# A change to a kernel

A Trainium2 kernel in raw Bass. Each change is traced through the code before it is run; then its result is given, and at the end why.

## The inputs

From the reference program:

~~~python
D_MODEL = 1024
BATCH = 1
SEQ = 256
DEPTH = 1
GRID_W = 64
CTX_LEN = 256
HEAD_DIM = 64
A_HEADS = 4
A_KV_HEADS = 2
A_WIDTH = A_HEADS * HEAD_DIM
A_KV_WIDTH = A_KV_HEADS * HEAD_DIM
HY_WIDTH = 256
HY_ORDER = 2
HY_IN = (HY_ORDER + 1) * HY_WIDTH
HY_BANDS = 16
HY_EMB_DIM = 1 + 2 * HY_BANDS
HY_HIDDEN = 64
HY_FILTER_CH = 2 * HY_ORDER * HY_WIDTH
HY_FAST_DECAY = 0.3
HY_SLOW_DECAY = 1.5
HY_TARGET = 1e-2
D_HEADS = 4
D_VALUE_DIM = 2 * HEAD_DIM
D_WIDTH = D_HEADS * D_VALUE_DIM
D_QK_WIDTH = D_HEADS * 2 * HEAD_DIM
MIX_WIDTH = A_WIDTH + HY_WIDTH + D_WIDTH
IN_SPLITS = (A_WIDTH, A_WIDTH + A_KV_WIDTH, A_WIDTH + 2 * A_KV_WIDTH, A_WIDTH + 2 * A_KV_WIDTH + HY_IN, A_WIDTH + 2 * A_KV_WIDTH + HY_IN + D_QK_WIDTH, A_WIDTH + 2 * A_KV_WIDTH + HY_IN + 2 * D_QK_WIDTH)
IN_WIDTH = A_WIDTH + 2 * A_KV_WIDTH + HY_IN + 2 * D_QK_WIDTH + D_WIDTH
D_FF = 2816
ROPE_THETA = 10000.0
Q_BLOCK = 128
EPS = 1e-6
DEPTH_2 = 2
HEAD_DIM_2 = D_MODEL // 16
SB_HEADS = 6
def setup_inputs(seed=0):
    out = dict(first_inputs(seed))
    for name, value in second_inputs(seed + 1).items():
        if name != "x":
            out[name + "_2"] = value
    return out
def setup_inputs(seed=0):
    import zlib
    import numpy as np
    out = dict(_drawn_inputs(seed))
    spreads = {}
    factors = {'norm1_g': 7.772,
     'norm2_g': 6.061,
     'qn_a': 8.0,
     'kn_a': 8.0,
     'qn_d': 8.0,
     'kn_d': 8.0,
     'lam_q1': 7.451,
     'lam_k1': 8.0,
     'lam_q2': 7.361,
     'lam_k2': 8.0,
     'hy_conv_b': 4.648,
     'hy_fb3': 5.408,
     'hy_freq': 8.0,
     'g_out': 6.52,
     'ffn_conv_b': 8.0,
     'sb_qn_g_2': 8.0,
     'sb_kn_g_2': 8.0,
     'ml_conv_b_2': 4.542,
     'ml_i_b_2': 64.0,
     'sg_vn_g_2': 64.0,
     'sg_b_2': 64.0,
     'out_g_2': 14.049,
     'norm2_g_2': 28.017}
    for name, (base, spread) in spreads.items():
        noise = np.random.default_rng([zlib.crc32(name.encode()), seed]).standard_normal(out[name].shape)
        drawn = base * np.exp(spread * noise) if base else spread * noise
        out[name] = jnp.asarray(drawn.astype(out[name].dtype))
    for name, factor in factors.items():
        out[name] = (out[name] * factor).astype(out[name].dtype)
    return out
~~~

## The kernel

This version passes the check below. Parts that the changes do not touch are left out, as marked.

~~~python
import math
from contextlib import ExitStack
import numpy as np
import concourse.bass as bass
from concourse import mybir
ALU = mybir.AluOpType
ACT = mybir.ActivationFunctionType
F32 = mybir.dt.float32
U32 = mybir.dt.uint32
AX = mybir.AxisListType
P = 128
D = 1024
KC = D // P
T = 256
# ... lines 15 to 24 left out
HY = 256
# ... lines 26 to 29 left out
LAYERS = 2
# ... lines 31 to 36 left out
PH = 8
NK = 128
TOPK = 16
EXPERTS = NK * NK
NSEL = PH * TOPK
WSLOTS = 3
WSIZE = 4096
ROW_TOKENS = 96
TD = T - ROW_TOKENS
GTOK = P // PH
RGROUPS = ROW_TOKENS // GTOK
ROWS = RGROUPS * TOPK
RING = 8
VALUE_LEAD = 8
XTILES = EXPERTS // P
XQ = XTILES // 4
# ... lines 53 to 59 stand in the diff
POOL_ROWS, SUM_LAG = 12, 9
DOTS_BEFORE, DOTS_NUM = 18, 4
EXP_AFTER, SELECT_AFTER = 20, 22
LOWER, UPPER = (0, 1, 2, 3), (4, 5, 6, 7)
# ... lines 64 to 68 left out
COUNTS = dict.fromkeys((
    "gate_in", "y2_done", "sbk_squared", "sbk_mean", "sbk_rooted", "sbk_ready",
    "ml_conv", "ml_exp", "gate_ln", "gate_lf", "gate_a", "m_ready", "ml_d", "ml_w", "ml_v", "expm", "sg_squared",
    "sg_v", "o_exp", "ws_masked", "best_sub", "best_exp", "gate_ready", "w_first"), 1)
COUNTS.update(dict.fromkeys(("sb_wexp", "sb_spm", "sb_w", "ml_d0", "ml_p"), 6))
# ... lines 74 to 80 stand in the diff
_at = 0
for _name, _n in [("bmod", 48), ("n1g", 8), ("n2g", 8), ("hcw", 18), ("hcb", 6), ("gout", 8),
                  ("fcw", 66), ("fcb", 22), ("fb1", 1), ("fb2", 1), ("freq", 1)]:
    C1[_name] = _at
# ... lines 85 to 95 left out
        self.full, self.free = full, free
# ... lines 97 to 104 left out
    def wait_full(self, eng, name):
        bank, n = self.where[name]
        eng.wait_ge(self.full[bank], n + 1)
    def wait_read(self, eng, name):
        bank, n = self.where[name]
        eng.wait_ge(self.free[bank], n + 1)
# ... lines 111 to 121 left out
def build(nc, ins, out):
    ctx = ExitStack()
    with ctx:
# ... lines 125 to 131 left out
        jobs = Jobs(psum_full, psum_free)
        XT = sb("XT", [P, KC, T])
        HT = sb("HT", [P, KC, T])
        arena = sb("arena", [P, ARENA])
        WR = arena[:, 0:WSLOTS * WSIZE].rearrange("p (n c) -> p n c", n=WSLOTS)
        SQF = arena[:, WSLOTS * WSIZE:MAIN]
# ... lines 138 to 140 left out
        def const(n):
            c_at[0] += n
            return KON[:, c_at[0] - n:c_at[0]]
        IDENT, ONES, NONES, LE, LT, NGE = (const(P) for _ in range(6))
        EROW = const(MLH * P)
        COS = const(TB * 32).rearrange("p (b d) -> p b d", b=TB)
        SIN = const(TB * 32).rearrange("p (b d) -> p b d", b=TB)
# ... lines 148 to 153 stand in the diff
        base = sb("base", [P, 1])
        a_at = [MAIN]
        def take(*shape):
            n = int(np.prod(shape))
            v = arena[:, a_at[0]:a_at[0] + n]
            a_at[0] += n
            assert a_at[0] <= ARENA, a_at[0]
            if len(shape) == 2:
                v = v.rearrange("p (a b) -> p a b", a=shape[0])
            if len(shape) == 3:
                v = v.rearrange("p (a b c) -> p a b c", a=shape[0], b=shape[1])
            return v
# ... lines 166 to 199 left out
        Y = view(cc_at, TB, D)
        QT = view(cc_at + 2048, 6, T)
        GAIN = view(kt_at, A_COLS)
        FW3 = view(pr_at, D)
        DECAY = view(pr_at + D, TB, HY)
        ABSH = view(kf_at, TB, 2, 512)
        UT = view(FH_at, 6, T)
        U = view(FH_at + 2048, TB, 768)
        AC = view(cc_at + 4096, 2, 512)
# ... lines 209 to 221 left out
        Y2 = take(TB, D)
# ... lines 223 to 225 left out
        WA = view(wa_at, XTILES, TD)
        QP = view(wa_at, 16, T)
        XG = view(wa_at + 16 * T, KC, T)
        a_at[0] = wa_at + 48 * TD
        SC = take(TB, 16 * NK)
        CAND = take(4, 256)
        SV = take(TB, 256)
        SI = take(TB, 256)
        SIF = take(TB, 256)
# ... lines 235 to 241 stand in the diff
        XNG = take(2, D)
        oh_at = a_at[0]
        OH = take(4, BATCH, P)
        SELT = take(3, T)
        YP = [view(oh_at, D), view(oh_at + D, D), XNG[:, 0, :], XNG[:, 1, :]]
        RC = small[:, 80:82]
        EG, GG, ACTV = (small[:, n * ROWS:(n + 1) * ROWS] for n in range(3))
# ... lines 249 to 254 left out
            "heads_rooted", "heads_ready", "score_max", "probs_mixed", "yf_ready", "y_squared", "y_mean",
            "y_rooted", "y_ready", "conv_a", "gelu_a", "gated")}
        LAYER_NAMES = (
            "columns_in", "layer_params_in", "keys_in", "gate_in", "sb_wexp", "y2_done", "l_squared", "l_added", "l_rooted",
# ... lines 259 to 265 stand in the diff
        now = [0]
        gathered = [sem(f"gathered{j}") for j in range(RING)]
        tick, out_written = sem("tick"), sem("out_written")
        def s(name):
            return S1[name] if name in S1 else S2[name]
        def since(name):
            return now[0] * COUNTS.get(name, 0)
# ... lines 273 to 278 left out
        ctx.enter_context(nc.allow_non_contiguous_dma("layouts"))
        block = ctx.enter_context(nc.Block())
        loads, first_tile = [], []
        ITEMS = [("A", b, h) for b in range(TB) for h in range(4)] + \
# ... lines 283 to 290 stand in the diff
            return SQF[:, 3072 + (t % 2) * 512:3584 + (t % 2) * 512] if t >= MODS_BEFORE_ATTENTION else \
                view(kt_at + A_COLS, 1024)[:, (t % 2) * 512:(t % 2 + 1) * 512]
        def item_parts(i):
            kind, b, h = ITEMS[i]
# ... lines 295 to 297 left out
        def mixes_before(i):
            return sum(ITEMS[n][0] == "D" for n in range(i))
        def bc(ap, *shape):
            return ap.broadcast_to(list(shape))
# ... lines 302 to 304 left out
        PAIRS = TB * PH
        @block.tensor
        def _(pe):
# ... lines 308 to 310 left out
            def begin(name, banks=range(8)):
                bank = banks[turn.get(tuple(banks), 0) % len(banks)]
                turn[tuple(banks)] = turn.get(tuple(banks), 0) + 1
                jobs.place(name, bank)
                n = jobs.where[name][1]
                if n:
                    pe.wait_ge(psum_free[bank], n)
                return psum[bank]
            def end(mm, name):
                mm.then_inc(psum_full[jobs.where[name][0]], 1)
                while used_up:
                    used_up.pop()["last"] = (psum_full[jobs.where[name][0]], jobs.where[name][1] + 1)
            def weights(src, width):
                n = len(loads)
                if callable(src):
                    src = src(now[0])
                tile = {"src": src, "width": width, "n": n, "last": None}
# ... lines 328 to 332 left out
            def mm(o, a, b, start, stop):
                return pe.matmul(o, a, b, start=start, stop=stop, skip_group_check=True)
# ... lines 335 to 375 left out
            def transposes(name, parts, rows=P, banks=range(8)):
                ps = begin(name, banks)
                for j, part in enumerate(parts):
                    last = pe.transpose(ps[0:rows, j * P:(j + 1) * P], part, IDENT)
                end(last, name)
# ... lines 381 to 617 left out
            for layer in range(LAYERS):
# ... lines 619 to 737 left out
                pe.wait_ge(s("y2_ready"), since("y2_ready") + 1)
# ... lines 739 to 746 left out
                for g in range(4):
                    if g == 2:
                        pe.wait_ge(s("y2_ready"), since("y2_ready") + 2)
# ... lines 750 to 754 left out
                for g in range(4):
                    if g % 2 == 1:
                        used_up.append(out_tiles[g // 2][0])
                    close_job(f"lo{g}", out_tiles[g // 2][1], HT, [g % 2 * 256, g % 2 * 256 + P], range(4))
                pe.wait_ge(s("keys_in"), since("keys_in") + 16)
                def sub_scores(t, b):
                    jobs.wait_read(pe, f"pq{2 * t + 1}")
                    name = f"sc{b}{t}"
                    ps = begin(name)
# ... lines 764 to 766 left out
                    end(last, name)
# ... lines 768 to 783 left out
                pe.wait_ge(s("l_normed"), since("l_normed") + 4)
                def expert_scores(q):
                    tile, w = weights(lambda layer: ins["peer_ut_2"][bass.ds(layer * (XQ * P) + q * P, P), :], WSIZE)
                    w = w.rearrange("p (k n) -> p k n", k=KC)
                    for a in range(2):
                        if a == 1:
                            used_up.append(tile)
                        ps = begin(f"u{2 * q + a}", LOWER)
                        for x in range(2):
                            c = (2 * a + x) * P
                            for k in range(KC):
# ... lines 795 to 804 stand in the diff
                        own = slice(b * NSEL, (b + 1) * NSEL)
                        transposes(f"sel{b}", [x[:, own] for x in (BI, BJ, GATE)], banks=UPPER)
                def gate_tiles(n):
                    pe.wait_ge(s("onehot"), since("onehot") + n + 1)
                    if n >= len(UPPER):
                        pe.wait_ge(s("g_stored"), since("g_stored") + n - len(UPPER) + 1)
                    ps = begin(f"g{n}", UPPER)
                    for x in range(BATCH):
                        last = mm(ps[:, x * P:(x + 1) * P], OH[:, 2 * (n % 2) + 1, x, :], OH[:, 2 * (n % 2), x, :], True, True)
                    end(last, f"g{n}")
                def expert_values(q):
# ... lines 816 to 818 left out
                    for a in range(4):
# ... lines 820 to 822 left out
                        for m in range(KC):
                            last = mm(psum[4 + m // 2][:, (m % 2) * T:(m % 2) * T + TD], w[:, a, m * P:(m + 1) * P],
                                      WA[:, i, :], i == 0 and m % 2 == 0, False)
                    last.then_inc(s("v_used"), 1)
                    tile["last"] = (s("v_used"), since("v_used") + q + 1)
                def row_values(g):
                    pe.wait_ge(s("yp_ready"), since("yp_ready") + g + 1)
                    for m in range(KC):
                        c = (m % 2) * T + TD + g * GTOK
                        last = mm(psum[4 + m // 2][:, c:c + GTOK], YP[g % 4][:, m * P:(m + 1) * P], SELG,
                                  False, g == RGROUPS - 1)
                        if g == RGROUPS - 1 and m % 2 == 1:
# ... lines 835 to 843 stand in the diff
                for n, bank in enumerate(UPPER):
                    jobs.place(f"y{n}", bank)
                    pe.wait_ge(psum_free[bank], jobs.where[f"y{n}"][1])
                due = [(g + 1) * XQ // RGROUPS + 2 for g in range(RGROUPS - 1)]
                for q in range(XQ):
                    expert_values(q)
                    if q in due:
                        row_values(due.index(q))
                row_values(RGROUPS - 1)
# ... lines 853 to 857 left out
        def _(act):
# ... lines 859 to 864 left out
            def copy_out(name, dst, src):
                jobs.wait_full(act, name)
                act.activation(dst, src, ACT.Copy).then_inc(psum_free[jobs.where[name][0]], 1)
            def bank(name):
                return psum[jobs.where[name][0]]
            def free(name):
                return psum_free[jobs.where[name][0]]
            act.wait_ge(s("params_in"), 32)
            act.activation(CE[:, :, :], CS[:, :, :], ACT.Exp, scale=-1.0).then_inc(s("silu_exp"), 1)
            def modulation_row(t):
# ... lines 875 to 877 left out
                act.activation(mod_rows(t), bank(f"modr{t}")[:, :], ACT.Copy).then_inc(free(f"modr{t}"), 1)
# ... lines 879 to 940 left out
            for g in range(3):
                jobs.wait_full(act, f"ut{g}")
                act.activation(U[:, :, g * 256:(g + 1) * 256],
                               bank(f"ut{g}")[:, :].rearrange("p (b c) -> p b c", b=TB),
                               ACT.Copy).then_inc(free(f"ut{g}"), 1)
# ... lines 946 to 984 left out
            act.activation(y_squares[:, :, 512:D], Y[:, :, 512:D], ACT.Square).then_inc(s("y_squared"), 1)
# ... lines 986 to 1000 left out
            for layer in range(LAYERS):
# ... lines 1002 to 1079 left out
                root("y2_rooted", y2_stats[:, :, SBH:16], lambda: act.wait_ge(s("y2_mean"), since("y2_mean") + 1))
# ... lines 1081 to 1089 left out
                act.activation(y2_stats[:, :, 0:SBH], y2_stats[:, :, 0:SBH], ACT.Sqrt).then_inc(s("y2_rooted"), 1)
# ... lines 1091 to 1102 left out
                for t in range(4):
                    for j in range(2):
                        m = 2 * t + j
                        copy_out(f"pq{m}", QP[:, 2 * m:2 * m + 2, :],
# ... lines 1107 to 1113 left out
                def row_activations(g):
                    act.wait_ge(s("row_summed"), since("row_summed") + POOL_ROWS)
                    act.wait_ge(s("rows_used"), since("rows_used") + (g + 1) * TOPK - POOL_ROWS)
                    own = ACTV[:, g * TOPK:(g + 1) * TOPK]
                    act.activation(own, own, ACT.Gelu_apprx_tanh).then_inc(s("row_acts"), 1)
                def expert_activations(m):
                    ps = bank(f"u{m}")[:, 0:2 * TD].rearrange("p (i t) -> p i t", i=2)
# ... lines 1121 to 1124 left out
                    if done < TD:
                        last = act.activation(WA[:, 2 * m:2 * m + 2, done:TD], ps[:, :, done:TD],
                                              ACT.Gelu_apprx_tanh)
                    last.then_inc(s("acts_in") if done else free(f"u{m}"), 1)
                def gate_onehots(n):
                    act.wait_ge(s("onehot_raw"), since("onehot_raw") + n + 1)
                    for x in range(BATCH):
                        at = n * BATCH + x
                        rows = OH[:, 2 * (n % 2), x, :]
                        last = act.activation(rows, rows, ACT.Copy, scale=SELT[:, 2, at:at + 1])
                    last.then_inc(s("onehot"), 1)
                def gates_out(n):
                    jobs.wait_full(act, f"g{n}")
                    i = 2 * pairs_before(n)
                    act.activation(
# ... lines 1140 to 1154 stand in the diff
                        act.wait_ge(s("best_sub"), since("best_sub") + 1)
                        act.activation(GATE, GATE, ACT.Exp).then_inc(s("best_exp"), 1)
                    if m == SELECT_AFTER + 1:
                        for b in range(TB):
                            copy_out(f"sel{b}", SELT[:, :, b * P:(b + 1) * P],
# ... lines 1160 to 1162 left out
                        act.wait_ge(s("gate_moved"), layer * 32 + 16)
# ... lines 1164 to 1167 left out
                for g in range(RGROUPS):
                    row_activations(g)
                act.wait_ge(s("row_acts"), since("row_acts") + RGROUPS)
            for g in range(4):
                copy_out(f"xo{g}", Y2[:, :, g * 256:(g + 1) * 256],
                         bank(f"xo{g}")[:, :].rearrange("p (b c) -> p b c", b=TB))
        @block.vector
        def _(dve):
            begin_block()
            steps = Steps(dve, steps_dve)
            def bank(name):
                return psum[jobs.where[name][0]]
            def free(name):
                return psum_free[jobs.where[name][0]]
            def reading(name):
                jobs.wait_full(dve, name)
                return bank(name)
# ... lines 1185 to 1188 left out
            def mean_square(name, slot):
                ps = reading(name)
                dve.tensor_scalar(rstd[:, slot, :], ps[:, 0:T], 1.0 / D, EPS, ALU.mult, ALU.add
# ... lines 1192 to 1199 left out
            def lambda_dots():
# ... lines 1201 to 1203 left out
                dve.tensor_reduce(lam[:, 0:2], HTMP[:, 0:2, 0:HD], AX.X, ALU.add).then_inc(s("lam_dots"), 1)
# ... lines 1205 to 1390 left out
            def gate_tokens(order):
                for b in range(TB):
                    name = f"yi{order}{b}"
                    ps = reading(name)
                    dst = U[:, b, 0:HY] if order == 0 else Y[:, b, 256:512]
# ... lines 1396 to 1402 left out
            for i in range(len(ITEMS) + 1):
# ... lines 1404 to 1418 left out
                if i == 10:
# ... lines 1420 to 1423 left out
                    dve.sem_inc(s("y_done"), 1)
# ... lines 1425 to 1435 left out
            dve.sem_inc(s("y_done"), 1)
# ... lines 1437 to 1458 left out
            def conv_gate(f):
# ... lines 1460 to 1462 left out
                for j in range(2):
                    c = 2 * f + j
                    a, src = AC[:, f % 2, j * T:(j + 1) * T], ps[:, j * T:(j + 1) * T]
# ... lines 1466 to 1474 left out
                dve.sem_inc(s("conv_a"), 1)
            def gate(f):
# ... lines 1477 to 1481 left out
                dve.sem_inc(free(f"fv{f}"), 1)
# ... lines 1483 to 1501 left out
            for layer in range(LAYERS):
# ... lines 1503 to 1510 left out
                def inverse_columns(n):
# ... lines 1512 to 1515 left out
                    dve.sem_inc(s("column_ready"), 1)
# ... lines 1517 to 1526 left out
                for c in range(6):
                    name = f"mq{c}"
                    src = SQF[:, 2048 + c % 2 * T:2048 + (c % 2 + 1) * T]
                    dve.tensor_tensor(src, reading(name)[:, 0:T], rstd[:, 0, :], ALU.mult).then_inc(free(name), 1)
# ... lines 1531 to 1541 left out
                dve.sem_inc(s("ml_conv"), 1)
# ... lines 1543 to 1559 left out
                dve.tensor_copy(BC, ps[:, 0:12].rearrange("p (b h) -> p b h", b=TB)).then_inc(free("bc"), 1)
                jobs.wait_read(dve, "bc")
# ... lines 1562 to 1586 left out
                dve.sem_inc(s("ml_d"), 1)
# ... lines 1588 to 1647 left out
                dve.sem_inc(s("y2_done"), 1)
# ... lines 1649 to 1670 left out
                def normalise(part):
                    steps(dve.reciprocal(st[:, :, part], st[:, :, part]))
                    dve.tensor_tensor(y[:, :, part, :], y[:, :, part, :],
                                      bc(st[:, :, part].unsqueeze(3), P, TB, part.stop - part.start, HD),
                                      ALU.mult).then_inc(s("y2_ready"), 1)
                dve.wait_ge(s("y2_rooted"), since("y2_rooted") + 1)
# ... lines 1677 to 1681 left out
                dve.wait_ge(s("y2_rooted"), since("y2_rooted") + 2)
# ... lines 1683 to 1694 left out
                for g in range(4):
                    dve.tensor_tensor(HT[:, 2 * g:2 * g + 2, :], XG[:, 2 * g:2 * g + 2, :],
                                      bc(rstd[:, 0, :].unsqueeze(1), P, 2, T), ALU.mult
                                      ).then_inc(s("l_normed"), 1)
# ... lines 1699 to 1717 left out
                def choose(b, t):
                    jobs.wait_read(dve, f"sc{b}{t}")
                    top16([(SC[:, b, n * NK:(n + 1) * NK], SV[:, b, n * TOPK:(n + 1) * TOPK],
                            SI[:, b, n * TOPK:(n + 1) * TOPK]) for n in range(4 * t, 4 * t + 4)])
                    wide = (P, 2, TOPK, TOPK)
                    at = b * NSEL + t * 2 * TOPK
                    own, subs = slice(at, at + 2 * TOPK), slice(t * 4 * TOPK, (t + 1) * 4 * TOPK)
                    h0 = 2 * (t % 2)
                    sv, sif = (x[:, b, subs].rearrange("p (h c k) -> p h c k", c=2, k=TOPK) for x in (SV, SIF))
                    steps.later(dve.tensor_copy(SIF[:, b, subs], SI[:, b, subs].bitcast(U32)))
                    steps(dve.tensor_tensor(
                        CAND[:, h0:h0 + 2, :].rearrange("p h (a b) -> p h a b", a=TOPK),
                        bc(sv[:, :, 0, :].unsqueeze(3), *wide), bc(sv[:, :, 1, :].unsqueeze(2), *wide), ALU.add))
                    top16([(CAND[:, h0 + h, :], BV[:, at + h * TOPK:at + (h + 1) * TOPK],
                            BP[:, at + h * TOPK:at + (h + 1) * TOPK]) for h in range(2)])
                    ranks, numbers = (BA[:, own], BB[:, own]), (BI[:, own], BJ[:, own])
                    steps.later(dve.tensor_scalar(ranks[0].bitcast(U32), BP[:, own].bitcast(U32), 4, None,
                                                  ALU.logical_shift_right))
                    steps(dve.tensor_scalar(ranks[1].bitcast(U32), BP[:, own].bitcast(U32), 15, None,
                                            ALU.bitwise_and))
                    steps.later(dve.tensor_copy(ranks[0], ranks[0].bitcast(U32)))
                    steps(dve.tensor_copy(ranks[1], ranks[1].bitcast(U32)))
                    eqs, prods = ([x[:, 2 * n:2 * n + 2, :].rearrange("p h (k a) -> p h k a", k=TOPK)
                                   for n in range(2)] for x in (EQ, PROD))
                    found = [steps.later(dve.tensor_tensor(
                        eq, bc(rank.rearrange("p (h k) -> p h k", k=TOPK).unsqueeze(3), *wide),
                        bc(IOTA[:, 0:TOPK].unsqueeze(1).unsqueeze(1), *wide), ALU.is_equal)) for eq, rank in zip(eqs, ranks)]
                    picked = []
                    for half in range(2):
                        steps.wait(found[half])
                        picked.append(steps.later(dve.tensor_tensor(
                            prods[half], eqs[half], bc(sif[:, :, half, :].unsqueeze(2), *wide), ALU.mult)))
                    for half in range(2):
                        steps.wait(picked[half])
                        done = steps.later(dve.tensor_reduce(
                            numbers[half].rearrange("p (h k) -> p h k", k=TOPK), prods[half], AX.X, ALU.add))
                    steps.wait(done)
# ... lines 1755 to 1767 stand in the diff
                                                 accum_out=ACTV[:, n:n + 1]).then_inc(s("rows_used"), 1)
                def onehots(n):
                    if n >= 2:
                        jobs.wait_full(dve, f"g{n - 2}")
                    at = n * BATCH
                    dve.tensor_tensor(OH[:, 2 * (n % 2):2 * (n % 2) + 2, :, :],
                                      bc(SELT[:, 0:2, at:at + BATCH].unsqueeze(3), P, 2, BATCH, P),
                                      bc(IOTA.unsqueeze(1).unsqueeze(1), P, 2, BATCH, P), ALU.is_equal
                                      ).then_inc(s("onehot_raw"), 1)
                def gate_first(n):
# ... lines 1778 to 1783 left out
                    ps = reading(f"g{n}")
# ... lines 1785 to 1788 left out
                def gate_second(m):
# ... lines 1790 to 1792 left out
                    ps = reading(f"u{m}")[:, 0:2 * TD].rearrange("p (i t) -> p i t", i=2)
                    w = WA[:, 2 * m:2 * m + 2, 0:done]
                    dve.tensor_tensor(w, ps[:, :, 0:done], w, ALU.mult).then_inc(free(f"u{m}"), 1)
                def row_sums(first, count):
                    for n in range(first, first + count):
                        g, m = n // TOPK, ROWS + n
                        j = m % RING
                        y, w = YP[g % 4], ACTV[:, n:n + 1]
                        if n % TOPK == 0 and g >= 4:
                            dve.wait_ge(s("yp_used"), since("yp_used") + g - 3)
                        dve.wait_ge(gathered[j], layer * slot_uses(j) + (m // RING + 1) * 16)
                        if n % TOPK == 0:
                            dve.tensor_scalar(y, GR[j], w, None, ALU.mult).then_inc(s("rows_used"), 1)
                        else:
                            dve.scalar_tensor_tensor(y, GR[j], w, y, ALU.mult, ALU.add).then_inc(s("rows_used"), 1)
# ... lines 1808 to 1816 stand in the diff
                dve.tensor_tensor(gt, bv, bc(bv[:, :, 0:1], P, PAIRS, TOPK), ALU.subtract
                                  ).then_inc(s("best_sub"), 1)
                steps(dve.tensor_scalar(base[:, :], base[:, :], float(EXPERTS), None, ALU.add))
                row_dots(POOL_ROWS, 2)
                dve.wait_ge(s("best_exp"), since("best_exp") + 1)
                steps(dve.tensor_reduce(BP[:, 0:PAIRS], gt, AX.X, ALU.add))
                steps(dve.reciprocal(BP[:, 0:PAIRS], BP[:, 0:PAIRS]))
                dve.tensor_tensor(gt, gt, bc(BP[:, 0:PAIRS].unsqueeze(2), P, PAIRS, TOPK), ALU.mult
                                  ).then_inc(s("gate_ready"), 1)
                row_dots(POOL_ROWS + 2, DOTS_BEFORE - POOL_ROWS - 2)
# ... lines 1827 to 1831 left out
                for m in range(FIRST_GATED, PAIRS_U):
                    if gated_before(m):
                        gate_second(m)
                    for n in range(gated_before(m), gated_before(m + 1)):
# ... lines 1836 to 1838 left out
                        if n == GBATCHES - 1:
                            for last in range(GBATCHES - 4, GBATCHES):
                                jobs.wait_read(dve, f"g{last}")
                            dve.sem_inc(s("w_first"), 1)
                    upto = min(ROWS, DOTS_BEFORE + (m + 1 - FIRST_GATED) * DOTS_NUM // 2)
                    row_dots(dots, upto - dots)
                    dots = upto
                row_dots(dots, ROWS - dots)
                dve.wait_ge(s("gate_moved"), layer * 32 + 32)
                for g in range(RGROUPS):
                    own = slice(g * TOPK, (g + 1) * TOPK)
                    dve.wait_ge(s("row_acts"), since("row_acts") + g + 1)
                    steps(dve.tensor_tensor(ACTV[:, own], ACTV[:, own], GG[:, own], ALU.mult))
                    row_sums(g * TOPK, TOPK)
                for g in range(4):
                    ps = reading(f"y{g}")
# ... lines 1855 to 1860 left out
        @block.gpsimd
        def _(pool):
            begin_block()
            def slot_uses(j):
# ... lines 1865 to 1881 stand in the diff
                        n = m % ROWS
                        j = m % RING
                        if RING <= m < RING + POOL_ROWS:
                            pool.wait_ge(s("row_summed"), since("row_summed") + m - RING + 1)
                        elif m >= RING:
# ... lines 1887 to 1894 stand in the diff
                def add_squares(n):
                    two = SQ[:, 0, 0:2, :]
                    for g in (1, 2, 3):
                        pool.wait_ge(s("l_squared"), since("l_squared") + 4 * n + g + 1)
                        if g > 1:
                            pool.wait_ge(s("l_added"), since("l_added") + 3 * n + g - 1)
                        pool.tensor_tensor(two, two, SQ[:, 0, 2 * g:2 * g + 2, :], ALU.add
# ... lines 1902 to 1919 stand in the diff
                    pool.wait_ge(gathered[j], layer * slot_uses(j) + (n // RING + 1) * 16)
# ... lines 1921 to 1927 stand in the diff
                    if n >= 2:
                        gathers("peer_u_2", RING + n - 2, 1)
# ... lines 1930 to 1938 stand in the diff
        def _(sp):
            begin_block()
            def load(dst, src, name):
                sp.dma_start(dst, src).then_inc(s(name), 16)
            def stream(tile, before, src):
# ... lines 1944 to 1946 left out
                dst = WR[:, n % WSLOTS, 0:tile["width"]]
                if len(src.shape) == 3:
                    dst = dst.rearrange("p (a d) -> p a d", a=src.shape[1])
                sp.dma_start(dst, src).then_inc(weights_in[n % WSLOTS], 16)
            load(CS[:, :, :], ins["c"], "params_in")
            load(CP[:, :], ins["cols_1"], "params_in")
            for n, tile in enumerate(loads):
                stream(tile, loads[n - WSLOTS], tile["src"])
# ... lines 1955 to 1985 left out
            rows = out.rearrange("a (b p) d -> p (a b) d", p=P)
            for g in range(4):
                jobs.wait_read(sp, f"xo{g}")
                sp.dma_start(rows[:, :, g * 256:(g + 1) * 256], Y2[:, :, g * 256:(g + 1) * 256]
                             ).then_inc(out_written, 16)
            sp.wait_ge(out_written, 64)
def _tiles(w, width):
    k, n = w.shape
    return np.ascontiguousarray(w.reshape(k // P, P, n // width, width).transpose(2, 1, 0, 3)).reshape(
        n // width, P, (k // P) * width)
def _strip(w, cuts):
    return np.concatenate([_tiles(w[:, a:a + n], n)[0] for a, n in cuts], axis=1)
def _columns(v):
    v = np.asarray(v)
    return np.ascontiguousarray(v.reshape(-1, P).T)
def _pad(v):
    return np.concatenate([v.reshape(-1, 1), np.zeros((P - v.size, 1), v.dtype)])
def _constants():
    f = np.float32
    i = np.arange(P)
    le = (i[:, None] <= i[None, :]).astype(f)
    lt = (i[:, None] < i[None, :]).astype(f)
    nge = -(i[:, None] >= i[None, :]).astype(f)
    erow = np.zeros((P, MLH, P), f)
    for h in range(MLH):
        erow[h, h] = 1.0
    n_freq = HD // 4
    inv = (10000.0 ** (-np.arange(n_freq, dtype=f) / f(n_freq))).astype(f)
# ... lines 2014 to 2019 stand in the diff
    pos = t.astype(np.float64)
    tt = (pos / (T - 1))[:, None]
    w = 2.0 * math.pi * pos[:, None] / T
    bands = np.linspace(1e-4, 15, 16)
# ... lines 2024 to 2030 stand in the diff
    split = lambda m: m.reshape(TB, P, T).transpose(1, 0, 2)
    dft = np.stack([split(np.cos(th)), split(np.sin(th)), split(np.cos(th).T / T), split(np.sin(th).T / T)],
                   axis=1).astype(f)
    return consts, np.ascontiguousarray(decay), np.ascontiguousarray(dft)
def kernel(**inputs):
    import concourse.bacc as bacc
    from concourse.bass_utils import run_bass_kernel_spmd
    a = {k: np.asarray(v) for k, v in inputs.items()}
    cat = np.concatenate
    consts, decay, dft = _constants()
    channel = lambda x: np.ascontiguousarray(x[0].T.reshape(KC, P, T).transpose(1, 0, 2))
    w_in = a["w_in"][0]
    w_in = cat([w_in[:, 0:256], w_in[:, 1280:1792], w_in[:, 256:384], w_in[:, 1792:2304], w_in[:, 384:512],
                w_in[:, 2304:2816], w_in[:, 512:1280]], axis=1)
    w_up = a["w_up"][0]
    w_up = cat([w_up[:, 0:FF].reshape(D, FC // 2, 256), w_up[:, FF:].reshape(D, FC // 2, 256)], axis=2)
    w_down = a["w_down"][0].reshape(FC // 2, 2, P, D).transpose(0, 2, 1, 3).reshape(FC // 2, P, 2 * D)
    rep = lambda v, n: np.tile(v[0], n)
    gains = cat([rep(a["qn_a"], 4), rep(a["qn_d"], 8), rep(a["kn_a"], 2), rep(a["kn_d"], 8)])
    rows = cat([a["lam_q1"][0], a["lam_k1"][0], a["lam_q2"][0], a["lam_k2"][0], a["hy_bias"][0].reshape(-1)])
    every = lambda v: np.ascontiguousarray(np.broadcast_to(v, (P, v.shape[-1])))
    cols_1 = cat([_columns(a["b_mod"][0]), _columns(a["norm1_g"][0]), _columns(a["norm2_g"][0]),
                  _columns(a["hy_conv_w"][0]), _columns(a["hy_conv_b"][0]), _columns(a["g_out"][0]),
                  _columns(a["ffn_conv_w"][0]), _columns(a["ffn_conv_b"][0]),
                  _pad(a["hy_fb1"][0]), _pad(a["hy_fb2"][0]), _pad(a["hy_freq"][0])], axis=1)
    w2 = a["w_in_2"]
    w2 = cat([w2[:, :, 0:1152], w2[:, :, 1920:3212], w2[:, :, 1152:1920]], axis=2)
    cuts = Z_TILES + [(Z_COLS, 384), (Z_COLS + 384, 384)]
    cols_2 = [cat([_columns(a["norm1_g_2"][l]), _columns(a["norm2_g_2"][l]), _columns(a["ml_conv_w_2"][l]),
# ... lines 2060 to 2062 left out
                  axis=1) for l in range(LAYERS)]
    both = lambda f: np.ascontiguousarray(cat([f(l) for l in range(LAYERS)], axis=0))
    wide = lambda w: _strip(w, [(c, 512) for c in range(0, w.shape[1], 512)])
    arrays = {
        "x": channel(a["x"]), "ctx": channel(a["ctx"]),
        "c": np.ascontiguousarray(np.stack([a["c"][0], a["c_ctx"]]).reshape(2, KC, P).transpose(2, 1, 0)),
# ... lines 2069 to 2091 left out
    got = run_bass_kernel_spmd(nc, [{f"in_{k}": v for k, v in arrays.items()}], core_ids=[0])
    return got.results[0]["out"]
~~~

## The check

Each version is built for the chip and then run in the instruction-level simulator with its race detector on. The run must end, and the outputs must be finite and agree with the reference within bounds. A version can fail by a data race, a semaphore race, a deadlock, NaN or inf, wrong values, a read of memory that it has not written, or a refusal by the build. The simulator fills memory that was never written with NaN and refuses most reads of bytes that still belong to an earlier tile.

## Change 1, to the kernel above

~~~diff
--- before.py
+++ after.py
@@ -53,7 +53,7 @@
 HALF = XTILES // 2
 BATCH = 4
 GBATCHES = TD // BATCH
-ARENA = 46204
+ARENA = 46196
 MAIN = WSLOTS * WSIZE + 4096
 PAIRS_U = XTILES // 2
 FIRST_GATED = 24
@@ -74,7 +74,7 @@
 COUNTS.update(dict.fromkeys(("l_rooted", "ml_ready", "y2_squared", "y2_mean", "y2_rooted", "y2_ready"), 2))
 COUNTS.update(dict.fromkeys(("onehot_raw", "onehot", "g_stored"), GBATCHES))
 COUNTS.update(columns_in=16, layer_params_in=16, keys_in=16, l_squared=8, l_added=6, l_normed=4, x_weighted=KC, z_weighted=KC, mq_scaled=6, column_ready=2, l_inverse=2, sb_exp=3,
-              idx_ready=4, row_product=POOL_ROWS, row_summed=POOL_ROWS, v_used=XQ, row_acts=RGROUPS,
+              idx_ready=4, idx_picked=1, xng_ready=2 * RGROUPS, row_product=POOL_ROWS, row_summed=POOL_ROWS, v_used=XQ, row_acts=RGROUPS,
               acts_in=sum(gated_before(m) > 0 for m in range(PAIRS_U)), yp_ready=RGROUPS, yp_used=RGROUPS - 1,
               rows_used=2 * ROWS - POOL_ROWS)
 C1 = {}
@@ -148,6 +148,7 @@
         IOTA = const(P)
         SELG = const(GTOK)
         PAIR = const(2)
+        OWN = const(PH)
         ZT = const(T)
         rstd = sb("rstd", [P, 2, T])
         small = sb("small", [P, 3 * ROWS])
@@ -235,7 +236,7 @@
         EQ = take(4, 256)
         PROD = take(4, 256)
         BA, BB, BP, BV, BI, BJ, GATE, EIDX = (take(TB * NSEL) for _ in range(8))
-        XNS = take(D)
+        PICK = take(RGROUPS * NSEL)
         assert a_at[0] <= wa_at + XTILES * TD
         a_at[0] = wa_at + XTILES * TD
         GR = [SQF[:, n * D:(n + 1) * D] for n in range(4)] + [take(D) for _ in range(RING - 4)]
@@ -259,7 +260,7 @@
             "l_normed", "x_weighted", "l_inverse", "column_ready", "z_weighted", "mq_scaled", "sbk_squared", "sbk_mean", "sbk_rooted", "sbk_ready", "sb_exp", "sb_spm", "sb_w",
             "ml_conv", "ml_exp", "ml_ready", "gate_ln", "gate_lf", "gate_a", "m_ready", "ml_d0", "ml_d",
             "ml_w", "ml_p", "ml_v", "expm", "sg_squared", "sg_v", "o_exp", "ws_masked", "y2_squared", "y2_mean",
-            "y2_rooted", "y2_ready", "best_sub", "best_exp", "idx_ready", "row_product", "row_summed", "rows_moved", "onehot_raw", "idx_moved", "gate_ready", "gate_moved",
+            "y2_rooted", "y2_ready", "best_sub", "best_exp", "idx_ready", "row_product", "row_summed", "xng_ready", "onehot_raw", "idx_picked", "gate_ready", "gate_moved",
             "onehot", "g_stored", "w_first", "acts_in", "v_used", "row_acts", "yp_ready",
             "yp_used", "rows_used")
         S2 = {n: sem(n) for n in LAYER_NAMES}
@@ -283,8 +284,9 @@
                 [("D", b, h) for b in range(TB) for h in range(4)]
         LF = GA[:, 0:2, 0:MLH]
         GATE_A = GA[:, 2:4, 0:MLH]
-        bounce = nc.dram_tensor("bounce", (2, ROW_TOKENS, NSEL), F32).ap()
-        row_tokens = nc.dram_tensor("row_tokens", (ROW_TOKENS, D), F32).ap()
+        bounce = nc.dram_tensor("bounce", (ROW_TOKENS, NSEL), F32).ap()
+        IDX_AFTER = 5
+        SPREAD_AFTER = [0, 1, 27, 34, 42, 50]
         QA = view(one_end, TB * 2, 2 * HD)
         STAT = view(one_end + 512, 4, 24)
         def mod_rows(t):
@@ -795,10 +797,29 @@
                                 last = mm(ps[:, x * TD:(x + 1) * TD], w[:, k, c:c + P], HT[:, k, 0:TD],
                                           k == 0, k == KC - 1)
                         end(last, f"u{2 * q + a}")
+                        if 2 * q + a in SPREAD_AFTER:
+                            spread_rows(SPREAD_AFTER.index(2 * q + a))
+                        if 2 * q + a == IDX_AFTER:
+                            row_indices()
                         if 2 * q + a == SELECT_AFTER:
                             selections()
                         for n in range(gated_before(2 * q + a), gated_before(2 * q + a + 1)):
                             gate_tiles(n)
+                def spread_rows(g):
+                    own = slice(TD + g * GTOK, TD + (g + 1) * GTOK)
+                    for half in range(2):
+                        transposes(f"xn{g}{half}", [bc(HT[:, 4 * half + j, own].unsqueeze(2), P, GTOK, PH)
+                                                    for j in range(4)], banks=UPPER)
+                def row_indices():
+                    pe.wait_ge(s("idx_ready"), since("idx_ready") + 4)
+                    for half in range(2):
+                        ps = begin(f"ix{half}", UPPER)
+                        for j in range(RGROUPS // 2):
+                            t0 = P - ROW_TOKENS + (half * RGROUPS // 2 + j) * GTOK
+                            last = mm(ps[:, j * NSEL:(j + 1) * NSEL],
+                                      bc(IDENT[:, t0:t0 + GTOK].unsqueeze(2), P, GTOK, PH),
+                                      EIDX[:, NSEL:2 * NSEL], True, True)
+                        end(last, f"ix{half}")
                 def selections():
                     pe.wait_ge(s("gate_ready"), since("gate_ready") + 1)
                     for b in range(TB):
@@ -835,9 +856,6 @@
                             end(last, f"y{m // 2}")
                     if g < RGROUPS - 1:
                         last.then_inc(s("yp_used"), 1)
-                for half in range(2):
-                    transposes(f"xn{half}", [HT[:, 4 * half + j, TD:T] for j in range(4)], rows=ROW_TOKENS,
-                               banks=UPPER)
                 for q in range(XQ):
                     expert_scores(q)
                 pe.wait_ge(s("w_first"), since("w_first") + 1)
@@ -1140,15 +1158,21 @@
                         WA[:, i:XTILES, n * BATCH:(n + 1) * BATCH].rearrange("p i t -> p t i"),
                         bank(f"g{n}")[:, :].rearrange("p (x i) -> p x i", x=BATCH)[:, :, i:XTILES], ACT.Copy
                         ).then_inc(s("g_stored"), 1)
-                for half in range(2):
-                    copy_out(f"xn{half}", XNS[0:ROW_TOKENS, half * 512:(half + 1) * 512],
-                             bank(f"xn{half}")[0:ROW_TOKENS, :])
+                def rows_spread(g):
+                    if g >= 2:
+                        act.wait_ge(s("rows_used"), since("rows_used") + (g - 1) * TOPK - POOL_ROWS)
+                    for half in range(2):
+                        jobs.wait_full(act, f"xn{g}{half}")
+                        act.activation(XNG[:, g % 2, half * 512:(half + 1) * 512], bank(f"xn{g}{half}")[:, :],
+                                       ACT.Copy).then_inc(s("xng_ready"), 1)
                 def row_sum(n):
                     act.wait_ge(s("row_product"), since("row_product") + n + 1)
                     act.activation(GR[n % RING], GR[n % RING], ACT.Copy, accum_out=ACTV[:, n:n + 1]
                                    ).then_inc(s("row_summed"), 1)
                 for m in range(PAIRS_U):
                     expert_activations(m)
+                    if m in SPREAD_AFTER:
+                        rows_spread(SPREAD_AFTER.index(m))
                     if 0 <= m - SUM_LAG < POOL_ROWS:
                         row_sum(m - SUM_LAG)
                     if m == EXP_AFTER:
@@ -1755,13 +1779,13 @@
                     if b == 1:
                         steps(dve.scalar_tensor_tensor(BA[:, own], BI[:, own], float(NK), BJ[:, own],
                                                        ALU.mult, ALU.add))
-                        steps(dve.tensor_scalar(BA[:, own], BA[:, own], base[:, 0:1], None, ALU.add))
-                        dve.tensor_copy(EIDX[:, own].bitcast(U32), BA[:, own]).then_inc(s("idx_ready"), 1)
+                        dve.tensor_scalar(EIDX[:, own], BA[:, own], base[:, 0:1], None, ALU.add
+                                          ).then_inc(s("idx_ready"), 1)
                 def row_dots(first, count):
                     for n in range(first, first + count):
                         g, j = n // TOPK, n % RING
                         if n % TOPK == 0 or n == POOL_ROWS:
-                            dve.wait_ge(s("rows_moved"), layer * (16 + RGROUPS * 16) + 16 + max(g + 1, 2) * 16)
+                            dve.wait_ge(s("xng_ready"), since("xng_ready") + 2 * (g + 1))
                         dve.wait_ge(gathered[j], layer * slot_uses(j) + (n // RING + 1) * 16)
                         dve.tensor_tensor_reduce(out=GR[j], in0=GR[j], in1=XNG[:, g % 2, :], scale=1.0,
                                                  scalar=0.0, op0=ALU.mult, op1=ALU.add,
@@ -1808,9 +1832,25 @@
                         dve.wait_ge(s("rows_used"), since("rows_used") + m + 1 - POOL_ROWS)
                         if n % TOPK == TOPK - 1:
                             dve.sem_inc(s("yp_ready"), 1)
+                def pick_indices():
+                    for half in range(2):
+                        ps = reading(f"ix{half}")
+                        n = RGROUPS // 2 * NSEL
+                        dve.tensor_tensor(
+                            PICK[:, half * n:(half + 1) * n].rearrange("p (g h k) -> p g h k", h=PH, k=TOPK),
+                            ps[:, 0:n].rearrange("p (g h k) -> p g h k", h=PH, k=TOPK),
+                            bc(OWN.unsqueeze(1).unsqueeze(3), P, RGROUPS // 2, PH, TOPK), ALU.mult
+                            ).then_inc(free(f"ix{half}"), 1)
+                    for half in range(2):
+                        jobs.wait_read(dve, f"ix{half}")
+                    steps(dve.tensor_reduce(ACTV.rearrange("p (g k) -> p g k", k=TOPK),
+                                            PICK.rearrange("p (g h k) -> p g k h", h=PH, k=TOPK), AX.X, ALU.add))
+                    dve.tensor_copy(EG.bitcast(U32), ACTV).then_inc(s("idx_picked"), 1)
                 for t in range(4):
                     choose(1, t)
-                for t in range(4):
+                choose(0, 0)
+                pick_indices()
+                for t in range(1, 4):
                     choose(0, t)
                 bv = BV.rearrange("p (h k) -> p h k", k=TOPK)
                 gt = GATE.rearrange("p (h k) -> p h k", k=TOPK)
@@ -1865,17 +1905,14 @@
                 return len(range(j, 2 * ROWS, RING)) * 16
             for layer in range(LAYERS):
                 begin_layer(layer)
-                def move_out(n, src, name):
-                    pool.dma_start(bounce[n], src[P - ROW_TOKENS:P, NSEL:2 * NSEL]).then_inc(s(name), 16)
-                def move_in(n, dst, name):
+                def move_out(src, name):
+                    pool.dma_start(bounce, src[P - ROW_TOKENS:P, NSEL:2 * NSEL]).then_inc(s(name), 16)
+                def move_in(dst, name):
                     pool.wait_ge(s(name), layer * 32 + 16)
                     pool.sem_inc(tick, 1)
                     pool.dma_start(dst.rearrange("p (g k) -> p g k", k=TOPK),
-                                   bounce[n].rearrange("(g t) (h k) -> (t h) g k", t=GTOK, k=TOPK)
+                                   bounce.rearrange("(g t) (h k) -> (t h) g k", t=GTOK, k=TOPK)
                                    ).then_inc(s(name), 16)
-                def spread_rows(g):
-                    pool.dma_start(XNG[:, g % 2, :], bc(row_tokens[g * GTOK:(g + 1) * GTOK, :].unsqueeze(1),
-                                                        GTOK, PH, D)).then_inc(s("rows_moved"), 16)
                 def gathers(table, first, count):
                     rows = ins[table].rearrange("l e d -> (l e) d")
                     for m in range(first, first + count):
@@ -1887,8 +1924,6 @@
                             pool.wait_ge(s("rows_used"), since("rows_used") + m - RING - POOL_ROWS + 1)
                         if m >= ROWS + VALUE_LEAD:
                             pool.wait_ge(s("v_used"), since("v_used") + (m - ROWS - VALUE_LEAD) // (ROWS // XQ) + 1)
-                        if m < ROWS and m % TOPK == RING - 1 and TOPK < m < (RGROUPS - 1) * TOPK:
-                            spread_rows(m // TOPK + 1)
                         pool.indirect_dma_start(
                             out=GR[j], out_offset=None, in_=rows, in_offset=bass.IndirectOffsetOnAxis(
                                 ap=EG[:, n:n + 1].bitcast(U32), axis=0)).then_inc(gathered[j], 16)
@@ -1902,18 +1937,8 @@
                                            ).then_inc(s("l_added"), 1)
                 add_squares(0)
                 add_squares(1)
-                for half in range(2):
-                    jobs.wait_read(pool, f"xn{half}")
-                pool.dma_start(row_tokens, XNS[0:ROW_TOKENS, :]).then_inc(s("rows_moved"), 16)
-                pool.wait_ge(s("rows_moved"), layer * (16 + RGROUPS * 16) + 16)
-                pool.sem_inc(tick, 1)
-                spread_rows(0)
-                spread_rows(1)
                 jobs.wait_read(pool, "sc03")
-                pool.wait_ge(s("idx_ready"), since("idx_ready") + 4)
-                move_out(0, EIDX, "idx_moved")
-                move_in(0, EG, "idx_moved")
-                pool.wait_ge(s("idx_moved"), layer * 32 + 32)
+                pool.wait_ge(s("idx_picked"), since("idx_picked") + 1)
                 pool.sem_inc(tick, 1)
                 def row_product(n):
                     j = n % RING
@@ -1921,7 +1946,7 @@
                     pool.sem_inc(tick, 1)
                     pool.tensor_tensor(GR[j], GR[j], XNG[:, 0, :], ALU.mult).then_inc(s("row_product"), 1)
                 gathers("peer_u_2", 0, RING)
-                pool.wait_ge(s("rows_moved"), layer * (16 + RGROUPS * 16) + 48)
+                pool.wait_ge(s("xng_ready"), since("xng_ready") + 2)
                 pool.sem_inc(tick, 1)
                 for n in range(POOL_ROWS):
                     row_product(n)
@@ -1930,9 +1955,9 @@
                 at = RING + POOL_ROWS
                 gathers("peer_u_2", at - 2, 2)
                 pool.wait_ge(s("gate_ready"), since("gate_ready") + 1)
-                move_out(1, GATE, "gate_moved")
+                move_out(GATE, "gate_moved")
                 gathers("peer_u_2", at, 6)
-                move_in(1, GG, "gate_moved")
+                move_in(GG, "gate_moved")
                 gathers("peer_u_2", at + 6, ROWS - at - 6)
                 gathers("peer_v_2", ROWS, ROWS)
         @block.sync
@@ -2014,6 +2039,7 @@
     t = np.arange(T)
     ang = np.concatenate([(t // 64).astype(f)[:, None] * inv, (t % 64).astype(f)[:, None] * inv], axis=1)
     rope = [x.reshape(TB, P, 32).transpose(1, 0, 2).reshape(P, TB * 32) for x in (np.cos(ang), np.sin(ang))]
+    own = (i[:, None] % PH == np.arange(PH)[None, :]).astype(f)
     pair = (i[:, None] % 32 == np.arange(2)[None, :]).astype(f)
     iota = np.broadcast_to(np.arange(P, dtype=f), (P, P))
     selg = (i[:, None] // PH == np.arange(GTOK)[None, :]).astype(f)
@@ -2024,7 +2050,7 @@
     z = np.concatenate([tt, np.cos(bands * w), -np.sin(bands * w)], axis=1).T
     zt = np.concatenate([z, np.zeros((P - z.shape[0], T))])
     consts = np.concatenate([np.eye(P), np.ones((P, P)), -np.ones((P, P)), le, lt, nge, erow.reshape(P, -1),
-                             *rope, iota, selg, pair, zt], axis=1).astype(f)
+                             *rope, iota, selg, pair, own, zt], axis=1).astype(f)
     deltas = np.linspace(math.log(1e-2) / 1.5, math.log(1e-2) / 0.3, HY)
     decay = np.exp(-tt * np.abs(deltas)).astype(f).reshape(TB, P, HY).transpose(1, 0, 2)
     th = math.pi * (2 * t[None, :] + 1) * t[:, None] / (2 * T)
~~~

### Trace

1. The diff, hunk by hunk:
   - `ARENA` falls by 8 floats, and a constant `OWN` of `PH` = 8 columns is added, with `own` placed in `consts` between `pair` and `zt`.
   - `COUNTS` gains `idx_picked=1` and `xng_ready=2 * RGROUPS` = 12. `rows_moved` and `idx_moved` leave `LAYER_NAMES`.
   - `XNS` (1024 floats) becomes `PICK` (6 × 128 = 768).
   - `bounce` loses its leading 2 and `row_tokens` goes. `IDX_AFTER` and `SPREAD_AFTER` appear.
   - PE: the two `xn{half}` transposes are replaced by twelve jobs `xn{g}{half}`, and jobs `ix0` and `ix1` are added, all on `UPPER` (banks 4 to 7).
   - ACT: `copy_out(f"xn{half}")` is replaced by `rows_spread`, which writes `XNG` and counts `xng_ready`.
   - DVE: `EIDX` becomes a float, `row_dots` waits on `xng_ready`, and `pick_indices` is added after `choose(0, 0)`.
   - Pool: `spread_rows`, the `row_tokens` DMA, and the index bounce are removed; waits on `idx_picked` and `xng_ready` replace theirs.

2. Space: is the arena still large enough? `OWN` takes the 8 columns that `ARENA` gives up. `PICK` lies in the part followed by `a_at[0] = wa_at + XTILES * TD`, so its size does not move later takes. From `wa_at` the printed sizes are 7680 + 4096 + 1024 + 3 × 512 + 1024 + 1024 + 2048 + 768 = 19200 floats, below 128 × 160 = 20480. The assert holds.

3. Constant order: device side takes `SELG`, `PAIR`, `OWN`, `ZT`; host side concatenates `selg, pair, own, zt`. The orders match. Partition p = t·8 + h, and `own[p, h]` is one when p % 8 = h, which is what `pick_indices` needs.

4. Shapes of the spread: `GTOK` = 128/8 = 16, and `bc(HT[:, 4 * half + j, own].unsqueeze(2), P, GTOK, PH)` has 16 × 8 = 128 columns. Four parts fill 512 fp32 columns, one 2 KiB bank. For g = 5, `own` is 240 to 256, the end of T. The zero step is a later dimension along the partition and leaves dim 0 alone. In `row_indices`, the first t0 is 32 and the last is 32 + 80 = 112, so the slice ends at 128. Each half fills 3 × 128 = 384 columns. Nothing here leaves its tensor.

5. Are the indices exact? The second layer adds 16384, so the largest is 32767. The identity columns select one fp32 row each, `PICK` keeps the matching head, and the reduction over h adds zeros. `dve.tensor_copy(EG.bitcast(U32), ACTV)` converts at the end. Such integers lie below 2^24, the exact range of the VectorE arithmetic.

6. `XNG` reuse: `rows_spread(2)` overwrites slot 0 after `rows_used` reaches 16 − 12 = 4, thus DVE dots 12 to 15 of group 0. Pool products 0 to 11 are covered because ACT reaches `row_sum(11)` at m = 20, before m = 27, and waits there for `row_product` 12. For g = 3 the bound is 20, meaning rows through 31. The counts are right.

7. PSUM bookkeeping of the new jobs. `begin` does `jobs.place(name, bank)`, then `n = jobs.where[name][1]` and `pe.wait_ge(psum_free[bank], n)`. Here n numbers the job on its bank: `wait_read` asks for `free[bank] >= n + 1`. Each job must therefore raise `psum_free` of its bank once, or the next one there never starts. The question is who raises it for `xn{g}{half}`.

8. The removed consumer was `copy_out`, whose line is `act.activation(dst, src, ACT.Copy).then_inc(psum_free[jobs.where[name][0]], 1)`. The new one is `act.activation(XNG[:, g % 2, ...], bank(f"xn{g}{half}")[:, :], ACT.Copy).then_inc(s("xng_ready"), 1)`. That increments `xng_ready` and nothing else. No other changed line on ACT, DVE or Pool names `xn{g}{half}` with `free`, and the removed `jobs.wait_read(pool, f"xn{half}")` had only waited. The omitted lines are unchanged, and the jobs' new names are introduced by this diff. By contrast `pick_indices` does contain `.then_inc(free(f"ix{half}"), 1)`.

9. Run by hand. Call the next bank in the `UPPER` rotation p and the jobs already placed on the four banks k0 to k3, all freed.
   - After u0: `xn00` on p (needs k0) and `xn01` on p+1 (needs k1). Both start. ACT copies them, `xng_ready` = 2, and `psum_free` stays at k0 and k1.
   - After u1: `xn10` on p+2 and `xn11` on p+3 start likewise. `xng_ready` = 4, and `psum_free` stays at k2 and k3.
   - u2 to u5 use `LOWER`, freed by `expert_activations`, and proceed.
   - After u5: `row_indices` first waits for `idx_ready` 4, which DVE supplies through `choose(1, 0..3)`. Then `begin("ix0", UPPER)` wraps to p, whose job number is now k0 + 1, and waits for `psum_free[p] >= k0 + 1`. The value is k0.

10. Could another increment lift that bank? Later jobs on p are issued by PE after `ix0`, so their consumers cannot run. Which value the rotation starts from does not matter: the four `xn` jobs cover all four upper banks before `ix0`, whichever comes first. The earlier users of those banks, range(8) jobs included, count toward k0 already. PE stays at this wait.

11. Spread of the stall: DVE stands in `pick_indices` at `reading("ix0")`, `idx_picked` stays 0, Pool waits for it before `gathers("peer_u_2", 0, RING)`, and ACT waits for u6. SP holds at weight slots PE has not released. No engine has an independent way forward.

12. Another place: inserting `xn2` to `xn5` among the gate tiles shifts the rotation by two, so `gate_tiles(n)`, which waits for `g_stored` of n − 4, would reuse the bank of g{n−2}. Whether the `gate_first` release follows `gates_out` is in lines left out. This point lies after u27, beyond the stall.

13. Weighing: index arithmetic, space and `XNG` reuse hold on the printed lines. The missing `psum_free` increment for the `xn` jobs leaves `ix0` unable to begin in the first of the two layers, on every schedule, and ahead of the shifted gate banks. The forecast is a hang at `begin("ix0")`.

Verdict before the run: it deadlocks (chance of passing: 3 in 100).

### Result

The version was refused by the build.

~~~text
AssertionError: matmul: the stationary operand (lhsT) lowers to [[2048, 128], [1, 16], [0, 8]], which must be a [K, M] pattern with exactly one free dimension (got 3 dims including the partition dim); slice or rearrange lhsT so its free dims merge (the compiler back end: "RHS AP can only have one free dimension")
  line 860, in _: expert_scores(q)
  line 801, in expert_scores: spread_rows(SPREAD_AFTER.index(2 * q + a))
  line 811, in spread_rows: transposes(f"xn{g}{half}", [bc(HT[:, 4 * half + j, own].unsqueeze(2), P, GTOK, PH)
  line 381, in transposes: last = pe.transpose(ps[0:rows, j * P:(j + 1) * P], part, IDENT)
~~~

## Trying a fix

The message refuses a stationary operand `[[2048, 128], [1, 16], [0, 8]]`: `spread_rows` passes `HT` with 16 tokens and a zero step repeating each 8 times, two free dimensions where one is allowed. `row_indices` makes the same slip with `IDENT`. Moreover, as steps 7 to 10 found, the `xn` copies never raise `psum_free`. This repair has both repeats written out before TensorE reads them. Each `XNG` slot and `PICK` have exactly the needed 1024 and 768 columns and are idle then, so ScalarE can fill them without new space. `xng_ready` then announces that filling, the copy back raises `psum_free`, and readers use `wait_read`. Moving the `xn` jobs to `LOWER` keeps the upper rotation that step 12 questions.

~~~diff
--- before.py
+++ after.py
@@ -807,8 +807,8 @@
                             gate_tiles(n)
                 def spread_rows(g):
-                    own = slice(TD + g * GTOK, TD + (g + 1) * GTOK)
                     for half in range(2):
-                        transposes(f"xn{g}{half}", [bc(HT[:, 4 * half + j, own].unsqueeze(2), P, GTOK, PH)
-                                                    for j in range(4)], banks=UPPER)
+                        pe.wait_ge(s("xng_ready"), since("xng_ready") + 2 * g + half + 1)
+                        transposes(f"xn{g}{half}", [XNG[:, g % 2, (4 * half + j) * P:(4 * half + j + 1) * P]
+                                                    for j in range(4)], banks=LOWER)
                 def row_indices():
                     pe.wait_ge(s("idx_ready"), since("idx_ready") + 4)
@@ -816,7 +816,6 @@
                         ps = begin(f"ix{half}", UPPER)
                         for j in range(RGROUPS // 2):
-                            t0 = P - ROW_TOKENS + (half * RGROUPS // 2 + j) * GTOK
-                            last = mm(ps[:, j * NSEL:(j + 1) * NSEL],
-                                      bc(IDENT[:, t0:t0 + GTOK].unsqueeze(2), P, GTOK, PH),
+                            c = (half * RGROUPS // 2 + j) * P
+                            last = mm(ps[:, j * NSEL:(j + 1) * NSEL], PICK[:, c:c + P],
                                       EIDX[:, NSEL:2 * NSEL], True, True)
                         end(last, f"ix{half}")
@@ -1162,8 +1161,17 @@
                     if g >= 2:
                         act.wait_ge(s("rows_used"), since("rows_used") + (g - 1) * TOPK - POOL_ROWS)
+                    if g == 0:
+                        act.activation(PICK.rearrange("p (t h) -> p t h", h=PH),
+                                       bc(IDENT[:, P - ROW_TOKENS:P].unsqueeze(2), P, ROW_TOKENS, PH), ACT.Copy)
+                    own = slice(TD + g * GTOK, TD + (g + 1) * GTOK)
+                    for half in range(2):
+                        act.activation(XNG[:, g % 2, half * 512:(half + 1) * 512].rearrange(
+                            "p (k t h) -> p k t h", k=4, h=PH),
+                            bc(HT[:, 4 * half:4 * half + 4, own].unsqueeze(3), P, 4, GTOK, PH),
+                            ACT.Copy).then_inc(s("xng_ready"), 1)
                     for half in range(2):
                         jobs.wait_full(act, f"xn{g}{half}")
                         act.activation(XNG[:, g % 2, half * 512:(half + 1) * 512], bank(f"xn{g}{half}")[:, :],
-                                       ACT.Copy).then_inc(s("xng_ready"), 1)
+                                       ACT.Copy).then_inc(free(f"xn{g}{half}"), 1)
                 def row_sum(n):
                     act.wait_ge(s("row_product"), since("row_product") + n + 1)
@@ -1786,5 +1794,6 @@
                         g, j = n // TOPK, n % RING
                         if n % TOPK == 0 or n == POOL_ROWS:
-                            dve.wait_ge(s("xng_ready"), since("xng_ready") + 2 * (g + 1))
+                            for half in range(2):
+                                jobs.wait_read(dve, f"xn{g}{half}")
                         dve.wait_ge(gathered[j], layer * slot_uses(j) + (n // RING + 1) * 16)
                         dve.tensor_tensor_reduce(out=GR[j], in0=GR[j], in1=XNG[:, g % 2, :], scale=1.0,
@@ -1947,5 +1956,6 @@
                     pool.tensor_tensor(GR[j], GR[j], XNG[:, 0, :], ALU.mult).then_inc(s("row_product"), 1)
                 gathers("peer_u_2", 0, RING)
-                pool.wait_ge(s("xng_ready"), since("xng_ready") + 2)
+                for half in range(2):
+                    jobs.wait_read(pool, f"xn0{half}")
                 pool.sem_inc(tick, 1)
                 for n in range(POOL_ROWS):
~~~

Every stationary operand of the new jobs is now 128 contiguous columns, and each `xn` job frees its bank once. Each half of `XNG` and `PICK` is overwritten only after the job that read it is full. `xng_ready` still counts 12 a layer. The added risks are three free dimensions in a ScalarE copy, tighter `LOWER` rotation against `gate_second`, and the left-out gate lines. By the printed counts no wait closes a cycle, so passing is likelier than not. Chance of passing: 72 in 100.

The patched version passed the check.

The run confirms that the materialised operands build and the values agree, though no hunk was tested alone and the version was not run on a chip. The patch cures the fault for the check. It gives up transposing straight from `HT`: each `xn` transpose now waits for ScalarE to fill an `XNG` slot, and for groups 2 to 5 until that slot is free. Moving the jobs to `LOWER` was a precaution over left-out gate lines.

## Why change 1 failed

The build's message states the deciding rule: the free dimensions of a stationary operand must merge into one. A run of single steps and a repeat of step 0 never merge. Before the change the transposes took `HT[:, 4 * half + j, TD:T]`, one contiguous run, and the repetition over heads was left to a DMA in `spread_rows`.

On a chip. The build refuses this version, so no program exists and nothing reaches a chip.

The trace in hindsight. Step 4 went wrong. It checked columns, banks and slice ends, and said of the broadcast: "The zero step is a later dimension along the partition and leaves dim 0 alone." That settles the partition rule only. The operand form of `pe.transpose` and of `mm`'s second argument was not tested, though both `bc(...)` expressions were printed.

Steps 8 to 10 name a second, separate fault that the refusal hid: the new ACT copies never raise `psum_free`. It was not run by itself. The patched version does not have it, since its copies back increment `free(f"xn{g}{half}")`. Step 13 ranked that hang first, though the refusal precedes any run.

Step 12 is too broad: after two inserted jobs only the next two gate tiles take the bank of g{n−2}, and `begin` still waits on `psum_free`. The patched version puts the `xn` jobs on `LOWER`, so its run neither confirms nor refutes the doubt.

To carry over. When a change feeds a broadcast or multi-dimension view to a transpose or matmul as the stationary operand, write out its step-and-count list and check that the free dimensions merge into one, before tracing semaphores.
